# A change to a kernel

A Trainium2 kernel in raw Bass. Each change is traced through the code before it is run; then its result is given, and at the end why.

## The inputs

From the reference program:

~~~python
D_MODEL = 1024
BATCH = 1
SEQ = 512
DEPTH = 2
N_MIXERS = 2
N_RWKV = (DEPTH + 1) // 2
N_CONV = DEPTH // 2
RWKV_HEAD = 64
RWKV_HEADS = D_MODEL // RWKV_HEAD
D_DECAY_LORA = 64
D_AAA_LORA = 64
D_GATE_LORA = 128
N_LERP = 6
LNX_EPS = RWKV_HEAD * 1e-5
CONV_WIDTH = 31
CONV_LN_EPS = 1e-5
N_GROUPS = 4
EXPERTS_PER_GROUP = 8
N_EXPERTS = N_GROUPS * EXPERTS_PER_GROUP
TOP_K = 2
D_EXPERT = D_MODEL // 4
RMS_EPS = 1e-6
kernel_name = "hybrid_rwkv7_conformer_hmoe"
_drawn_inputs = setup_inputs
def setup_inputs(seed: int = 0) -> dict:
    key = jax.random.key(seed)
    ks = iter(jax.random.split(key, 64))
    D, f = D_MODEL, jnp.float32
    def nrm(shape, scale):
        return jax.random.normal(next(ks), shape, f) * scale
    def unif(shape, lo, hi):
        return jax.random.uniform(next(ks), shape, f, lo, hi)
    n_idx = jnp.arange(D, dtype=f) / (D - 1)
    w0_base = -7.0 + 5.0 * n_idx ** 0.9 + 0.5
    inp = {}
    inp["x"] = nrm((BATCH, SEQ, D), 1.0)
    inp["norm1_g"] = 1.0 + nrm((DEPTH, D), 0.02)
    inp["norm2_g"] = 1.0 + nrm((DEPTH, D), 0.02)
    inp["final_g"] = 1.0 + nrm((D,), 0.02)
    R = N_RWKV
    inp["rwkv_mu"] = unif((R, N_LERP, D), 0.0, 1.0)
    inp["rwkv_w_rkv"] = nrm((R, 3, D, D), D ** -0.5)
    inp["rwkv_w0"] = w0_base[None] + nrm((R, D), 0.1)
    inp["rwkv_w1"] = nrm((R, D, D_DECAY_LORA), D ** -0.5)
    inp["rwkv_w2"] = nrm((R, D_DECAY_LORA, D), 0.1 * D_DECAY_LORA ** -0.5)
    inp["rwkv_a0"] = nrm((R, D), 0.1)
    inp["rwkv_a1"] = nrm((R, D, D_AAA_LORA), D ** -0.5)
    inp["rwkv_a2"] = nrm((R, D_AAA_LORA, D), 0.1 * D_AAA_LORA ** -0.5)
    inp["rwkv_g1"] = nrm((R, D, D_GATE_LORA), D ** -0.5)
    inp["rwkv_g2"] = nrm((R, D_GATE_LORA, D), D_GATE_LORA ** -0.5)
    inp["rwkv_k_k"] = 0.85 + nrm((R, D), 0.02)
    inp["rwkv_k_a"] = 1.0 + nrm((R, D), 0.02)
    inp["rwkv_r_k"] = -0.04 + nrm((R, RWKV_HEADS, RWKV_HEAD), 0.02)
    inp["rwkv_ln_g"] = 1.0 + nrm((R, D), 0.02)
    inp["rwkv_ln_b"] = nrm((R, D), 0.02)
    inp["rwkv_w_o"] = nrm((R, D, D), D ** -0.5)
    Cn = N_CONV
    inp["conv_w_pw1"] = nrm((Cn, D, 2 * D), D ** -0.5)
    inp["conv_b_pw1"] = nrm((Cn, 2 * D), 0.02)
    inp["conv_w_dw"] = nrm((Cn, CONV_WIDTH, D), CONV_WIDTH ** -0.5)
    inp["conv_b_dw"] = nrm((Cn, D), 0.02)
    inp["conv_ln_g"] = 1.0 + nrm((Cn, D), 0.02)
    inp["conv_ln_b"] = nrm((Cn, D), 0.02)
    inp["conv_w_pw2"] = nrm((Cn, D, D), D ** -0.5)
    inp["conv_b_pw2"] = nrm((Cn, D), 0.02)
    inp["moe_w_group"] = nrm((DEPTH, D, N_GROUPS), D ** -0.5)
    inp["moe_b_group"] = nrm((DEPTH, N_GROUPS), 0.01)
    inp["moe_w_expert"] = nrm((DEPTH, D, N_EXPERTS), D ** -0.5)
    inp["moe_b_expert"] = nrm((DEPTH, N_EXPERTS), 0.01)
    inp["moe_w_gate"] = nrm((DEPTH, N_EXPERTS, D, D_EXPERT), D ** -0.5)
    inp["moe_w_up"] = nrm((DEPTH, N_EXPERTS, D, D_EXPERT), D ** -0.5)
    inp["moe_w_down"] = nrm((DEPTH, N_EXPERTS, D_EXPERT, D), D_EXPERT ** -0.5)
    return inp
def setup_inputs(seed=0):
    import zlib
    import numpy as np
    out = dict(_drawn_inputs(seed))
    spreads = {}
    factors = {'final_g': 3.004,
     'rwkv_w1': 3.97,
     'rwkv_w2': 3.971,
     'conv_b_pw1': 2.74,
     'conv_ln_b': 2.846,
     'conv_b_pw2': 3.231,
     'moe_b_expert': 2.922}
    for name, (base, spread) in spreads.items():
        noise = np.random.default_rng([zlib.crc32(name.encode()), seed]).standard_normal(out[name].shape)
        drawn = base * np.exp(spread * noise) if base else spread * noise
        out[name] = __import__('jax').numpy.asarray(drawn.astype(out[name].dtype))
    for name, factor in factors.items():
        out[name] = (out[name] * factor).astype(out[name].dtype)
    return out
~~~

## The kernel

This version passes the check below. Parts that the changes do not touch are left out, as marked.

~~~python
import numpy as np
import concourse.bass as bass
from concourse import mybir
from contextlib import ExitStack
D = 1024
T = 512
DEPTH = 2
P = 128
TT = T // P
C = D // P
N_EXP = 32
N_GRP = 4
# ... lines 13 to 29 left out
        self.tensor, self.at = tensor, start
    def take(self, *shape, parts=P):
        n = 1
        for s in shape:
            n *= s
        v = self.tensor[0:parts, self.at:self.at + n]
        self.at += n
        assert self.at <= self.tensor.shape[1], (self.at, self.tensor.shape)
        if len(shape) == 2:
            v = v.rearrange("p (a b) -> p a b", b=shape[1])
        if len(shape) == 3:
            v = v.rearrange("p (a b c) -> p a b c", b=shape[1], c=shape[2])
        return v
class Steps:
    def __init__(self, sem, n=0):
        self.sem, self.n = sem, n
# ... lines 46 to 51 left out
        self.made, self.sem, self.at, self.per_trip = made, sem, at, per_trip
    def by(self, trip):
        return self.per_trip * trip + self.at
    def now(self):
        assert self.made[0] % self.per_trip == self.at - 1, self.at
        self.made[0] += 1
        return self.sem
def signals(sem, n):
    made = [0]
    return [Signal(made, sem, i + 1, n) for i in range(n)]
class Turn:
    def __init__(self, sem, before):
        self.sem, self.before = sem, before
    def by(self, n):
        return self.before + n
def bass_hybrid_rwkv7_conformer_hmoe(nc, a, out):
# ... lines 68 to 75 left out
    with ctx:
        def sb(name, shape, dt=fp32):
            return ctx.enter_context(nc.sbuf_tensor(name, shape, dt))
        def sem(name):
            return ctx.enter_context(nc.semaphore(name))
# ... lines 81 to 83 left out
        ones = sb("ones", [P, P])
        earlier = sb("earlier", [P, P], bf16)
# ... lines 86 to 99 left out
        psum = ctx.enter_context(nc.psum_tensor("psum", [P, 8 * 512], fp32))
        bank = [psum[:, i * 512:(i + 1) * 512] for i in range(8)]
# ... lines 102 to 246 left out
                self.y_ready = sem("y_ready" + s)
# ... lines 248 to 258 left out
        def pool_constants():
            st = pool_consts
            def wait():
                nc.gpsimd.wait_ge(const_step, st.n)
# ... lines 263 to 268 left out
            st.done(nc.gpsimd.affine_select(out=ident[:], in_=ones[:], compare_op=ALU.is_equal, fill=0.0, base=0,
                                            pattern=[[-1, P]], channel_multiplier=1))
            st.done(nc.gpsimd.affine_select(out=earlier[:], in_=ones[:], compare_op=ALU.is_gt, fill=0.0, base=0,
                                            pattern=[[1, P]], channel_multiplier=-1))
# ... lines 273 to 464 left out
        def act_moe_norm(m, mixer, act):
# ... lines 466 to 476 left out
            def columns(t):
                act.wait_ge(m.hnT_in_psum.sem, m.hnT_in_psum.by(t + 1))
                for half in range(2):
                    nc.scalar.copy(m.hnT[:, 4 * half:4 * half + 4, t * P:(t + 1) * P],
                                   bank[NORM_BANKS[t % 2][half]].rearrange("p (c t) -> p c t", t=P)
                                   ).then_inc(m.hnT_ready.sem, 1)
# ... lines 483 to 519 left out
            def step(ins):
                dve.wait_ge(m.route, st.done(ins))
# ... lines 522 to 682 left out
            def step(ins):
                pool.wait_ge(m.factors_coded.sem, st.done(ins))
# ... lines 685 to 752 left out
        def pe_moe(m, pe):
# ... lines 754 to 758 left out
            with pe.Fori(0, rounds) as r:
# ... lines 760 to 762 left out
                def columns(p):
                    pe.wait_ge(m.x_in[p % 2], 16 * (N_PAIRS // 2) * r + 16 * (p // 2 + 1))
                    pe.wait_ge(m.xT_ready, ROWS_A_ROUND * r + (FREE1 + (rows_of(p - 1) if p else 0)))
                    wide = m.x[p % 2].rearrange("p (f c) -> p c f", c=C)
                    for c in range(C):
                        last = nc.tensor.transpose(bank[c // 4][:, (c % 4) * P:(c % 4 + 1) * P], wide[:, c, :], ident[:])
                        if p == 0 and c == C // 2 - 1:
                            last.then_inc(m.xT_in_psum, 1)
                    last.then_inc(m.xT_in_psum, 1)
# ... lines 772 to 892 left out
        def dve_moe(m, dve):
            rounds = load_rounds(m, dve)
            with dve.Fori(0, rounds) as r:
# ... lines 896 to 925 left out
                def gates_of_round():
# ... lines 927 to 930 left out
                    nc.vector.scalar_tensor_tensor(out=m.gate_now, in0=rank, scalar=-float(SLOTS), in1=m.gate_now,
                                                   op0=ALU.is_ge, op1=ALU.mult).then_inc(m.gates_step.sem, 1)
# ... lines 933 to 973 left out
        CH = 64
        HD = 64
        NCH = T // CH
        CP = NCH // 2
        PAIRS = D // P
# ... lines 979 to 981 left out
        class Rwkv:
            def __init__(self):
# ... lines 984 to 1000 left out
                self.hn = [m.take(D) for _ in range(2)]
# ... lines 1002 to 1004 left out
                self.ss, self.rstd = m.take(TT), m.take(TT)
                self.keep = m.take(T)
# ... lines 1007 to 1013 stand in the diff
                self.heads = m.take(P)
                self.head_mean = m.take(P)
# ... lines 1016 to 1022 left out
                lo = Arena(big, 0)
                (self.sig, self.a, self.cum, self.cprev, self.wc, self.winv, self.kraw, self.rraw, self.kk2, self.at,
                 self.kka, self.km, self.kt, self.rt, self.v) = (f.take(T) for _ in range(15))
# ... lines 1026 to 1049 stand in the diff
                (self.squares, self.rstd_step, self.hn_ready, self.hnT_in_psum, self.hnT_ready) = norm_turns(0)
                self.norm_banks = NORM_BANKS
                self.factors = sem("rwkv_factors")
# ... lines 1053 to 1055 left out
                (self.masks_ready, self.vec_in, self.vec_ready, self.lora_in,
                 self.wk_in, self.wr_in, self.wv_in, self.lora2_in, self.g2_in, self.var_read, self.s_ps, self.s_ready, self.pair_done,
                 self.mix_ps, self.mixed) = (sem("rwkv_" + n) for n in (
                    "masks_ready vec_in "
                    "vec_ready lora_in wk_in wr_in wv_in lora2_in g2_in var_read s_ps s_ready pair_done mix_ps "
                    "mixed").split())
                self.mu_in = sem("rwkv_mu_in")
                self.wo_in = [sem(f"rwkv_wo_in{j}") for j in range(PAIRS // 2)]
                self.xx_ready, self.lerped = sem("rwkv_xx_ready"), sem("rwkv_lerped")
# ... lines 1065 to 1090 stand in the diff
        def pe_wait(pe, s, value):
            pe.wait_ge(s, value)
            pe.sem_inc(pe_tick)
        def pool_rwkv_masks(m, pool):
            st = Steps(const_step, pool_consts.n)
            def step(ins):
                pool.wait_ge(const_step, st.done(ins))
            sel = nc.gpsimd.affine_select
# ... lines 1099 to 1103 left out
            for half in range(2):
# ... lines 1105 to 1107 left out
                one = ones[p, 0:CH]
                step(sel(out=m.upper[p, :], in_=one, compare_op=ALU.is_gt, fill=0.0, base=0, pattern=[[1, CH]],
                         channel_multiplier=-1))
                step(sel(out=m.upper_incl[p, :], in_=one, compare_op=ALU.is_ge, fill=0.0, base=0, pattern=[[1, CH]],
                         channel_multiplier=-1))
                step(sel(out=m.eye[p, :], in_=one, compare_op=ALU.is_equal, fill=0.0, base=0, pattern=[[-1, CH]],
                         channel_multiplier=1))
                step(sel(out=m.tmp_mask[p, :], in_=one, compare_op=ALU.is_ge, fill=0.0, base=0,
                         pattern=[[-16, CH // 16], [0, 16]], channel_multiplier=1))
                step(sel(out=m.block16[p, :], in_=m.tmp_mask[p, :], compare_op=ALU.is_ge, fill=0.0, base=15,
                         pattern=[[16, CH // 16], [0, 16]], channel_multiplier=-1))
                step(sel(out=m.u_in[p, :], in_=m.block16[p, :], compare_op=ALU.is_gt, fill=0.0, base=0,
# ... lines 1120 to 1128 stand in the diff
                sp.dma_start(h[:, t, :], a["x"].rearrange("b (t p) d -> (b t) p d", p=P)[t]).then_inc(h_in[t], 16)
            sp.dma_start(m.lora1, a["rwkv_lora1"]).then_inc(m.lora_in, 16)
            sp.dma_start(m.vec[:, W0:KA1, :], a["rwkv_vectors"]).then_inc(m.vec_in, 16)
# ... lines 1132 to 1149 left out
            sp.wait_ge(m.a_ps.sem, m.a_ps.by(0))
            load_lora(1, 1)
            sp.wait_ge(m.v_ps.sem, m.v_ps.by(0))
# ... lines 1153 to 1156 left out
            sp.wait_ge(m.rg_ps.sem, m.rg_ps.by(0))
# ... lines 1158 to 1164 left out
            for q in range(1, PAIRS - 2):
                sp.wait_ge(m.l_ps.sem, m.l_ps.by(q))
                load_v(q + 1)
                sp.wait_ge(m.rg_ps.sem, m.rg_ps.by(q))
# ... lines 1169 to 1175 left out
            sp.wait_ge(m.l_ps.sem, m.l_ps.by(PAIRS - 2))
            load_v(PAIRS - 1)
            sp.wait_ge(m.rg_ps.sem, m.rg_ps.by(PAIRS - 2))
# ... lines 1179 to 1181 left out
            sp.wait_ge(m.z_ps.sem, m.z_ps.by(PAIRS - 1))
# ... lines 1183 to 1218 left out
        def dve_rwkv_opening(m, dve):
# ... lines 1220 to 1234 left out
            def columns(t):
                dve.wait_ge(m.hnT_in_psum.sem, m.hnT_in_psum.by(t + 1))
                for half in range(2):
                    c = slice(4 * half, 4 * half + 4)
                    nc.vector.tensor_tensor(m.hnT[:, c, t * P:(t + 1) * P],
                                            bank[NORM_BANKS[t % 2][half]].rearrange("p (c t) -> p c t", t=P),
                                            m.g_col[:, c].unsqueeze(2).broadcast_to([P, 4, P]), ALU.mult
                                            ).then_inc(m.hnT_ready.sem, 1)
            def difference(t):
# ... lines 1244 to 1247 left out
                nc.vector.tensor_tensor(m.xx[:, :, first:end], m.hnT[:, :, first - 1:end - 1], m.hnT[:, :, first:end],
                                        ALU.subtract).then_inc(m.xx_ready, 1)
# ... lines 1250 to 1326 left out
        def half(i):
            return slice(64 * i, 64 * i + 64)
        def two_banks(i, lo_, n):
            return psum[:, i * 512:(i + 2) * 512].rearrange("p (b n) -> p b n", b=2)[:, :, lo_:lo_ + n]
        def four(x):
            return x.rearrange("p b (c t) -> p b c t", t=CH)
        def flat(x):
            return x.rearrange("p a b c -> p (a b c)") if len(x.shape) == 4 else x.rearrange("p a b -> p (a b)")
# ... lines 1335 to 1342 left out
        def pe_prepare_k(m, pe, q, c0, c1):
            if c0 == 0:
                pe_wait(pe, m.wk_in, 16 * q + 16)
                pe_wait(pe, m.sig_ready.sem, m.sig_ready.by(q))
            last = project(m, 1, m.xk, 0, c0, c1)
            if c1 == C:
                last.then_inc(m.k_ps.now(), 1)
        def pe_prepare_r(m, pe, q, c0, c1):
            if c0 == 0:
                pe_wait(pe, m.wr_in, 16 * q + 16)
                pe_wait(pe, m.a_ready.sem, m.a_ready.by(q))
            last = project(m, 0, m.xr, 1, c0, c1)
            if c1 == C:
                last.then_inc(m.r_ps.now(), 1)
        def head_sums(weights, src, places):
            for hd, late in ((0, 0), (1, 0), (0, 1), (1, 1)):
                b, lo_ = places[hd]
# ... lines 1360 to 1368 left out
        def pe_prepare_norm(m, pe, q):
            pe_wait(pe, m.kk2_ready.sem, m.kk2_ready.by(q))
            head_sums(m.heads, m.kk2, NORM_SUMS).then_inc(m.n2_ps.now(), 1)
        def pe_prepare_v(m, pe, q, c0, c1):
            if c0 == 0:
                pe_wait(pe, m.wv_in, 16 * q + 16)
                pe_wait(pe, m.rraw_ready.sem, m.rraw_ready.by(q))
            last = project(m, 2, m.xv, 1, c0, c1)
            if c1 == C:
                last.then_inc(m.v_ps.now(), 1)
        def act_prepare_sigmoids(m, act, q):
            act.wait_ge(m.pv_ready.sem, m.pv_ready.by(q))
            act.wait_ge(m.w_ps.sem, m.w_ps.by(q))
            nc.scalar.activation(m.sig, bank[0], ACT.Sigmoid, bias=m.pv[:, W0:W0 + 1]).then_inc(m.sig_ready.now(), 1)
            act.wait_ge(m.a_ps.sem, m.a_ps.by(q))
            nc.scalar.activation(m.a, bank[1], ACT.Sigmoid, bias=m.pv[:, A0:A0 + 1]).then_inc(m.a_ready.now(), 1)
        def act_prepare_k(m, act, q):
            act.wait_ge(m.k_ps.sem, m.k_ps.by(q))
            nc.scalar.copy(m.kraw, bank[0]).then_inc(m.kraw_ready.now(), 1)
            nc.scalar.activation(m.kk2, bank[0], ACT.Square, scale=m.pv[:, KK:KK + 1]).then_inc(m.kk2_ready.now(), 1)
        def act_prepare_r(m, act, q):
            act.wait_ge(m.r_ps.sem, m.r_ps.by(q))
# ... lines 1391 to 1402 left out
        def act_prepare_v(m, act, q):
            act.wait_ge(m.v_ps.sem, m.v_ps.by(q))
            nc.scalar.copy(m.v, bank[1]).then_inc(m.v_ready.now(), 1)
        TTn, STT, TS = nc.vector.tensor_tensor, nc.vector.scalar_tensor_tensor, nc.vector.tensor_scalar
# ... lines 1407 to 1412 left out
        def dve_prepare_decays(m, dve, q):
# ... lines 1414 to 1416 left out
            TTn(m.cprev, m.cum, m.sig, ALU.subtract).then_inc(m.cprev_ready.now(), 1)
        def dve_prepare_k(m, dve, q):
# ... lines 1419 to 1421 left out
            TTn(m.k2, m.kraw, m.km, ALU.mult).then_inc(m.k2_ready.now(), 1)
        def dve_prepare_norm(m, dve, q):
            dve_wait(dve, q, m.n2_ps)
# ... lines 1425 to 1427 left out
        def dve_prepare_rest(m, dve, q):
            dve_wait(dve, q, m.k2_ready, m.winv_ready)
            TTn(m.kt, m.k2, m.winv, ALU.mult).then_inc(m.kt_ready.now(), 1)
# ... lines 1431 to 1435 left out
            TTn(m.kka, m.kkn, m.a, ALU.mult).then_inc(m.kka_ready.now(), 1)
            dve_wait(dve, q, m.kka_ready)
            TTn(m.bt, m.kka, m.winv, ALU.mult).then_inc(m.bt_ready.now(), 1)
            dve_wait(dve, q, m.rraw_ready, m.wc_ready)
            TTn(m.rt, m.rraw, m.wc, ALU.mult).then_inc(m.rt_ready.now(), 1)
# ... lines 1441 to 1446 left out
        def pe_rwkv_pair(m, pe, q, more, before):
            nq, p = q + 1, q - 1
            def wait(*results):
                for s in results:
                    pe_wait(pe, s.sem, s.by(q))
            def mix_first(nh, c0, c1):
                for c in range(c0, c1):
                    pe.wait_ge(m.wo_in[c // 2], 16)
                    pe.wait_ge(m.pair_done, c + 1)
                    mix_add(m.yg, m.wo[:, c], 0, c, nh)
# ... lines 1457 to 1469 left out
            def product(lhs, rhs, b, lo_, crossed):
                for hd, cp, par in quadrants():
                    c = slice((2 * cp + par) * CH, (2 * cp + par + 1) * CH)
                    last = nc.tensor.matmul(
                        bank[b + hd][half(par ^ (hd & crossed)), lo_ + cp * CH:lo_ + (cp + 1) * CH],
                        lhs[half(hd), c], rhs[half(hd), c], start=True, stop=True)
                return last
            def crossing(lhs, rhs, b, lo_, wide, crossed):
                for cp in range(CP):
                    for hd in range(2):
# ... lines 1480 to 1492 stand in the diff
                return lambda hd, cp, par: x[half(par ^ hd), cp, hd * HD:(hd + 1) * HD]
            wait(m.rk_ready)
# ... lines 1495 to 1497 left out
            wait(m.v_ready)
# ... lines 1499 to 1502 left out
            if more:
                if before:
                    pe_wait(pe, m.g_ready.sem, m.g_ready.by(p))
                pe_prepare_low_rank(m, pe, nq)
            wait(m.btt_ready, m.ktt_ready)
            product(m.bt, m.at, 4, 0, 1)
            product(m.at, m.bt, 4, 256, 1).then_inc(m.l_ps.now(), 1)
            wait(m.vt_ready)
# ... lines 1511 to 1517 stand in the diff
            crossing(swapped(m.ld), swapped(m.ud), 4, 0, CH, 0)
            crossing(swapped(m.ud), swapped(m.ld), 4, 256, CH, 0).then_inc(m.l2_ps.now(), 1)
            if before:
# ... lines 1521 to 1527 stand in the diff
            crossing(mat(m.l2), mat(m.u2), 4, 0, CH, 1)
            crossing(mat(m.u2), mat(m.l2), 4, 256, CH, 1).then_inc(m.l4_ps.now(), 1)
            wait(m.l2_plus, m.v1_ready, m.bv_ready)
            crossing(mat(m.l2p), mat(m.v1), 6, 0, CH, 1).then_inc(m.v2_ps.now(), 1)
# ... lines 1532 to 1538 stand in the diff
            wait(m.u4_ready, m.l4_plus, m.v2_ready)
# ... lines 1540 to 1582 stand in the diff
                if (cp, par) != first_chunk:
                    nc.tensor.matmul(bank[2 + par][half(hd), cp * CH:(cp + 1) * CH], m.wz[half(par), hd, cp, 0:CH],
                                     m.mrb[half(par), hd, cp, :], start=True, stop=True)
# ... lines 1586 to 1591 left out
            last.then_inc(m.rg_ps.now(), 1)
            def add_to(b, lhs, rhs, first, unused=()):
                for hd, cp, par in quadrants():
                    if (cp, par) in unused:
                        continue
                    last = nc.tensor.matmul(bank[b + par][half(hd), cp * CH:(cp + 1) * CH], lhs(hd, cp, par),
                                            rhs(hd, cp, par), start=(first and cp == 0),
                                            stop=(not first and (cp, par) == first_chunk), skip_group_check=True)
                return last
            def z_of(hd, cp, par):
# ... lines 1602 to 1609 stand in the diff
                add_to(6, z_of, mat(m.mrb), True)
                outputs_from_values()
            fill = {0: 2, 1: 3, 3: 4, 4: 5, 6: 6}
            wait(m.gi_ready, m.s0_ps)
# ... lines 1614 to 1630 left out
            wait(m.rh_ready, m.z_ps)
# ... lines 1632 to 1637 left out
            last.then_inc(m.y_ps.now(), 1)
# ... lines 1639 to 1642 left out
        def act_moment_square(m, act, p):
            act.wait_ge(m.y_ready.sem, m.y_ready.by(p))
# ... lines 1645 to 1652 left out
        def act_rwkv_pair(m, act, q, more, before):
            nq, p = q + 1, q - 1
            def take(s, dst, src, done):
                act.wait_ge(s.sem, s.by(q))
                nc.scalar.copy(dst, src).then_inc(done.now(), 1)
# ... lines 1658 to 1664 left out
            if more:
                act_prepare_sigmoids(m, act, nq)
                nc.scalar.preload_act_table_set("natural_log_exp_and_others")
            if before:
                act.wait_ge(m.bv_ready.sem, m.bv_ready.by(q))
# ... lines 1670 to 1689 stand in the diff
                act_prepare_norm(m, act, nq)
                take(m.g_ps, m.g, bank[0], m.g_ready)
            for c in range(NCH - 1):
                cp, par = c // 2, c % 2
                if c == 0:
                    act.wait_ge(m.s0_ps.sem, m.s0_ps.by(q))
# ... lines 1696 to 1701 left out
            act.wait_ge(m.y_ps.sem, m.y_ps.by(q))
            nc.scalar.copy(m.y.rearrange("p (c b t) -> p b c t", b=2, t=CH),
                           two_banks(6, 0, 256).rearrange("p b (c t) -> p b c t", t=CH)).then_inc(m.y_ready.now(), 1)
# ... lines 1705 to 1709 left out
        def dve_moment_out(m, dve, p):
            dve_wait(dve, p, m.yrstd)
            TTn(m.yc, m.y, m.yr, ALU.mult).then_inc(m.yn1_ready.now(), 1)
# ... lines 1713 to 1716 left out
            TTn(m.yg[:, bass.ds(p, 1), :].rearrange("p o t -> p (o t)"), m.yc, m.c1, ALU.add).then_inc(m.pair_done, 1)
        def dve_rwkv_pair(m, dve, q, more, before):
            nq, p = q + 1, q - 1
            def w(*results):
                dve_wait(dve, q, *results)
            w(m.wc_ready)
            if before:
                dve_wait(dve, p, m.y_ready)
# ... lines 1725 to 1736 left out
            for bonus, p_, t in straightened(BONUSES):
                last = TTn(m.bv[p_, t], bonus, m.v[p_, t], ALU.mult)
            last.then_inc(m.bv_ready.now(), 1)
# ... lines 1740 to 1749 stand in the diff
            w(m.masked_l)
            diagonal = m.eye.unsqueeze(1).broadcast_to([P, CP, CH])
            TTn(m.v1[:, 0], m.ud[:, 0], diagonal, ALU.add)
            for par in range(2):
                last = TTn(m.v1[half(par), 1], m.ud[half(1 - par), 1], diagonal[half(1 - par)], ALU.add)
# ... lines 1755 to 1758 left out
            TTn(m.mrb, four(two_banks(6, 256, 256)), mask(m.upper_incl), ALU.mult).then_inc(m.masked_ub.now(), 1)
            w(m.l2_ready)
            TTn(m.l2p, m.l2, mask(m.eye), ALU.add).then_inc(m.l2_plus.now(), 1)
# ... lines 1762 to 1764 left out
            TTn(m.l4p, m.l4, mask(m.eye), ALU.add).then_inc(m.l4_plus.now(), 1)
            w(m.v2_ps)
            nc.vector.tensor_copy(m.v2, four(two_banks(6, 0, 256))).then_inc(m.v2_ready.now(), 1)
            if more:
                dve_prepare_k(m, dve, nq)
            w(m.l8_ps)
# ... lines 1771 to 1784 stand in the diff
            TTn(m.gi, four(two_banks(2, 256, 256)), mask(m.eye), ALU.add).then_inc(m.gi_ready.now(), 1)
            TTn(m.rh, four(two_banks(2, 0, 256)), m.rt.rearrange("p (c b t) -> p b c t", b=2, t=CH),
                ALU.add).then_inc(m.rh_ready.now(), 1)
            if more:
                w(m.rh_ready)
                dve_prepare_rest(m, dve, nq)
            nc.vector.tensor_copy(m.pt, m.vec[:, LNG:LNB + 1, bass.ds(q, 1)].rearrange("p n o -> p (n o)")
                                  ).then_inc(m.pt_ready.now(), 1)
            w(m.pt_ready, m.g_ready, m.bv_ready)
            STT(out=m.c1, in0=m.bv, scalar=m.pt[:, 1:2], in1=m.g, op0=ALU.add, op1=ALU.mult).then_inc(m.c1_ready.now(), 1)
# ... lines 1795 to 1803 left out
        def pe_mix_out(m, pe, src, wts, src_ready, after, begun=0, at_chunk=None, second=0):
# ... lines 1805 to 1830 left out
        def dve_mix(m, dve, t):
            dve.wait_ge(m.mix_ps, t + 1)
            b = 4 * (t % 2)
            nc.vector.tensor_tensor(h[:, t, :], psum[:, b * 512:(b + 2) * 512], h[:, t, :], ALU.add).then_inc(m.mixed, 1)
# ... lines 1835 to 1840 left out
        def pe_rwkv(m, pe):
            pe_rwkv_hidden(m, pe)
            pe_rwkv_hidden_gate(m, pe, 0, C // 2)
            pe.wait_ge(m.masks_ready, 1)
# ... lines 1845 to 1847 left out
            for c in range(C):
                pe.wait_ge(m.lerped, lerped(2, c))
                pe_prepare_k(m, pe, 0, c, c + 1)
# ... lines 1851 to 1857 stand in the diff
            pe_rwkv_pair(m, pe, 0, True, False)
            for q in range(1, PAIRS - 1):
                pe_rwkv_pair(m, pe, q, True, True)
            pe_rwkv_pair(m, pe, PAIRS - 1, False, True)
            pe_mix_out(m, pe, m.yg, [m.wo[:, c] for c in range(C)], m.pair_done, moe[0], begun=PAIRS - 1)
# ... lines 1863 to 1875 left out
        def dve_rwkv(m, dve):
# ... lines 1877 to 1888 left out
            dve.wait_ge(m.masks_ready, 1)
# ... lines 1890 to 1924 left out
        class Conv:
            def __init__(self):
# ... lines 1927 to 1968 left out
                self.product_ready = Turn(rw.hw_ha_in_psum.sem, 2)
                self.pool_tap = Turn(rw.yn1_ready.sem, 2 * PAIRS)
# ... lines 1971 to 1980 left out
        moe[0].factor_ready, moe[1].factor_ready = Turn(rw.lora2_in, 2 * 16 * PAIRS), Turn(rw.g_ready.sem, PAIRS)
# ... lines 1982 to 2151 left out
        def dve_conv(m, dve):
# ... lines 2153 to 2208 left out
            def centre(n, q):
                nc.vector.tensor_tensor(m.co[:, q, part(n)], m.co[:, q, part(n)], bank[3][:, part(n)],
                                        ALU.subtract).then_inc(m.centred, 1)
# ... lines 2212 to 2236 left out
        block = ctx.enter_context(nc.Block())
# ... lines 2238 to 2266 left out
        def _(sp):
# ... lines 2268 to 2270 left out
            sp.wait_ge(rw.pair_done, PAIRS)
# ... lines 2272 to 2278 left out
            sp.wait_ge(rw.mix_freed.sem, rw.mix_freed.by(1))
            sp_load_down(moe[0], sp, 0)
            sp.wait_ge(rw.mix_freed.sem, rw.mix_freed.by(2))
# ... lines 2282 to 2318 left out
        @block.gpsimd
        def _(pool):
# ... lines 2321 to 2326 stand in the diff
        @block.scalar
        def _(act):
            act_rwkv(rw, act)
            for m, mixer in ((moe[0], rw), (moe[1], cv)):
# ... lines 2331 to 2337 left out
        def _(dve):
# ... lines 2339 to 2347 left out
        def _(pe):
# ... lines 2349 to 2359 left out
def _laid_out(np, inputs):
    one = {n: inputs[n][0] for n in ("rwkv_mu", "rwkv_w_rkv", "rwkv_w0", "rwkv_a0", "rwkv_k_k", "rwkv_k_a", "rwkv_r_k",
# ... lines 2362 to 2396 left out
~~~

## The check

Each version is built for the chip and then run in the instruction-level simulator with its race detector on. The run must end, and the outputs must be finite and agree with the reference within bounds. A version can fail by a data race, a semaphore race, a deadlock, NaN or inf, wrong values, a read of memory that it has not written, or a refusal by the build. The simulator fills memory that was never written with NaN and refuses most reads of bytes that still belong to an earlier tile.

## Change 1, to the kernel above

~~~diff
--- before.py
+++ after.py
@@ -1007,7 +1007,8 @@
                 self.upper = m.take(CH)
                 self.upper_incl = m.take(CH)
                 self.u_in = m.take(CH)
-                self.l_in, self.l_out = m.take(CH), m.take(CH)
+                self.l_in, self.u_out, self.l_far = (m.take(CH) for _ in range(3))
+                self.l_mid = m.take(CP * CH // 2)
                 self.eye = m.take(CH)
                 self.block16 = m.take(CH)
                 self.tmp_mask = m.take(CH)
@@ -1026,24 +1027,24 @@
                 self.wprev, self.rs, self.kkn = self.cprev, self.kk2, self.kk2
                 self.bt, self.k2, self.rk = self.kka, self.km, self.sig
                 self.g, self.bv = f.take(T), f.take(T)
-                (self.ud, self.ld, self.lo_, self.mrb, self.lak, self.mrk, self.lv,
+                (self.ud, self.ld, self.uo, self.mrb, self.lak, self.mrk, self.lv,
                  self.gi) = (lo.take(2, CP, CH) for _ in range(8))
                 dead = Arena(big, hn_at)
                 (self.att, self.btt, self.ktt, self.vt) = (dead.take(CP, P) for _ in range(4))
-                self.dr, self.x1 = (dead.take(2, CP, 2 * CH) for _ in range(2))
-                self.wz = self.dr
+                self.wz, self.x1 = (dead.take(2, CP, 2 * CH) for _ in range(2))
                 (self.v1, self.u2, self.l2, self.u4, self.v2, self.l4) = (f.take(2, CP, CH) for _ in range(6))
-                self.v4, self.l8p, self.dt, self.mm, self.mt, self.m2p = (self.v1, self.u2, self.u4, self.l2, self.v2,
-                                                                          self.l4)
+                self.v4, self.l8p, self.dt, self.d = self.v1, self.u2, self.u4, self.l2
+                self.dt_moved = self.l8p[:, 0]
+                self.p32, self.p64 = self.l4, self.v2
                 self.rh = self.x1.rearrange("p h c t -> p (h c t)")[:, 0:T].rearrange(
                     "p (b c t) -> p b c t", b=2, t=CH)
-                self.l2p = self.mmp = self.gi
+                self.l2p = self.gi
                 self.l4p = self.ud
                 self.st = f.take(NCH, HD)
                 self.c1 = f.take(T)
                 assert f.at <= own_region
-                self.yc = self.dr.rearrange("p h c t -> p (h c t)")[:, 0:T]
-                self.y = self.dr.rearrange("p h c t -> p (h c t)")[:, T:2 * T]
+                self.yc = self.wz.rearrange("p h c t -> p (h c t)")[:, 0:T]
+                self.y = self.wz.rearrange("p h c t -> p (h c t)")[:, T:2 * T]
                 self.ysq = self.gi.rearrange("p b c t -> p (b c t)")
                 self.yr = self.x1.rearrange("p h c t -> p (h c t)")[:, T:2 * T]
                 self.wo = big[:, C * T:C * T + PAIRS * D].rearrange("p (q d) -> p q d", d=D)
@@ -1065,26 +1066,28 @@
                 (self.hw_ha_in_psum, self.hg_in_psum) = signals(sem("rwkv_hidden_in_psum"), 2)
                 self.lora1_scaled = sem("rwkv_lora1_scaled")
                 (self.hw_ready, self.ha_ready, self.hg_ready) = signals(sem("rwkv_hidden"), 3)
-                (self.w_ps, self.a_ps, self.k_ps, self.r_ps, self.n2_ps, self.v_ps) = signals(sem("rwkv_prepared_tensor"), 6)
+                (self.w_ps, self.a_ps, self.k_ps, self.n2_ps, self.r_ps, self.v_ps) = signals(sem("rwkv_prepared_tensor"), 6)
                 (self.sig_ready, self.a_ready, self.kraw_ready, self.kk2_ready, self.rraw_ready, self.wc_ready,
                  self.winv_ready, self.wprev_ready, self.ln_ready, self.rs_ready, self.v_ready) = signals(sem("rwkv_prepared_scalar"), 11)
                 (self.pv_ready, self.cum_ready, self.cprev_ready, self.km_ready, self.k2_ready, self.n2_ready,
                  self.kt_ready, self.kkn_ready, self.at_ready, self.kka_ready, self.bt_ready, self.rt_ready,
                  self.rk_ready) = signals(sem("rwkv_prepared_vector"), 13)
                 (self.abt_ps, self.ktt_ps, self.vt_ps, self.bonus_ps, self.l_ps, self.lk_ps, self.l2_ps, self.ub_ps,
-                 self.l4_ps, self.v2_ps, self.lv_ps, self.v4_ps, self.l8_ps, self.dt_ps, self.mm_ps, self.mt_ps,
-                 self.dr_ps, self.m2_ps, self.x1_ps, self.wz_ps, self.rg_ps, self.s0_ps,
-                 self.z_ps, self.y_ps) = signals(sem("rwkv_tensor_results"), 24)
+                 self.l4_ps, self.v2_ps, self.lv_ps, self.v4_ps, self.l8_ps, self.d_ps, self.dt_ps, self.p32_ps,
+                 self.d32_ps, self.dt32_ps, self.p64_ps, self.dt64_ps, self.wz_ps, self.rg_ps, self.s0_ps,
+                 self.z_ps, self.y_ps) = signals(sem("rwkv_tensor_results"), 25)
                 (self.g_ps, self.var_ps) = signals(sem("rwkv_gate_and_moments_in_psum"), 2)
                 (self.g_ready,) = signals(sem("rwkv_gate"), 1)
                 (self.att_ready, self.btt_ready, self.ktt_ready, self.l2_ready, self.u2_ready, self.l4_ready,
-                 self.u4_ready, self.lv_ready, self.v4_ready, self.mm_ready, self.dr_ready, self.x1_ready,
-                 self.wz1_ready, self.y_ready) = signals(sem("rwkv_scalar_results"), 14)
+                 self.u4_ready, self.lv_ready, self.v4_ready, self.d_ready,
+                 self.wz1_ready, self.y_ready) = signals(sem("rwkv_scalar_results"), 12)
                 (self.ysq_ready, self.yrstd) = signals(sem("rwkv_moments_scalar"), 2)
                 (self.wend_ready, self.bv_ready, self.masked_l, self.masked_lk, self.v1_ready,
-                 self.masked_ub, self.l2_plus, self.l4_plus, self.v2_ready, self.l8_plus, self.dt_ready, self.mt_ready,
-                 self.mm_plus, self.m2_plus, self.wz0_ready, self.gi_ready, self.rh_ready, self.pt_ready,
-                 self.c1_ready) = signals(sem("rwkv_vector_results"), 19)
+                 self.masked_ub, self.l2_plus, self.l4_plus, self.v2_ready, self.l8_plus, self.dt_ready,
+                 self.dt_moved_ready, self.p32_ready, self.d32_ready, self.dt32_ready, self.dt32_moved_ready,
+                 self.p64_ready, self.dt64_ready, self.wz0_ready, self.gi_ready, self.rh_ready, self.pt_ready,
+                 self.c1_ready) = signals(sem("rwkv_vector_results"), 23)
+                self.cleared = sem("rwkv_cleared")
                 (self.yn1_ready, self.yn2_ready) = signals(sem("rwkv_normed_vector"), 2)
                 (self.vsum_ready, self.vt_ready) = signals(sem("rwkv_centred_values"), 2)
         rw = Rwkv()
@@ -1120,9 +1123,21 @@
                          pattern=[[1, CH]], channel_multiplier=-1))
                 step(sel(out=m.l_in[p, :], in_=m.block16[p, :], compare_op=ALU.is_gt, fill=0.0, base=0,
                          pattern=[[-1, CH]], channel_multiplier=1))
-                step(sel(out=m.l_out[p, :], in_=one, compare_op=ALU.is_gt, fill=0.0, base=0, pattern=[[-1, CH]],
-                         channel_multiplier=1))
-            nc.gpsimd.tensor_tensor(m.l_out, m.l_out, m.l_in, ALU.subtract).then_inc(m.masks_ready, 1)
+                step(sel(out=m.u_out[p, :], in_=one, compare_op=ALU.is_ge, fill=0.0, base=-1,
+                         pattern=[[16, CH // 16], [0, 16]], channel_multiplier=-1))
+                pairs_of_blocks = [[0, CP], [-32, CH // 32], [0, 16]]
+                step(sel(out=m.l_mid[p, :], in_=ones[p, :], compare_op=ALU.is_ge, fill=0.0, base=-16,
+                         pattern=pairs_of_blocks, channel_multiplier=1))
+                step(sel(out=m.l_far[p, :], in_=one, compare_op=ALU.is_ge, fill=0.0, base=-32,
+                         pattern=[[0, CH]], channel_multiplier=1))
+                step(sel(out=m.l_mid[p, :], in_=m.l_mid[p, :], compare_op=ALU.is_ge, fill=0.0, base=31,
+                         pattern=[[0, CP], [32, CH // 32], [0, 16]], channel_multiplier=-1))
+            nc.gpsimd.memset(m.tmp_mask, 0.0).then_inc(m.masks_ready, 1)
+        def pool_rwkv(m, pool):
+            for q in range(PAIRS):
+                pool.wait_ge(m.l8_ps.sem, m.l8_ps.by(q))
+                nc.gpsimd.memset(m.p32.rearrange("p h c t -> p (h c t)"), 0.0)
+                nc.gpsimd.memset(m.p64.rearrange("p h c t -> p (h c t)"), 0.0).then_inc(m.cleared, 1)
         def sp_rwkv(m, sp):
             i = 0
             for t in range(TT):
@@ -1480,13 +1495,20 @@
                         for par in range(2):
                             w = rhs(hd, cp, par)
                             at = cp * wide + lo_
-                            last = nc.tensor.matmul(bank[b + hd][half(par ^ (hd & crossed)), at:at + w.shape[1]],
-                                                    lhs(hd, cp, par), w, start=True, stop=True)
+                            n = w.shape[1] if len(w.shape) == 2 else w.shape[1] * w.shape[2]
+                            to = bank[b + hd][half(par ^ (hd & crossed)), at:at + n]
+                            if len(w.shape) == 3:
+                                to = to.rearrange("p (b n) -> p b n", b=w.shape[1])
+                            last = nc.tensor.matmul(to, lhs(hd, cp, par), w, start=True, stop=True)
                 return last
             def mat(x):
                 return lambda hd, cp, par: x[half(par), hd, cp, :]
             def swapped(x):
                 return lambda hd, cp, par: x[half(par ^ hd), hd, cp, :]
+            def moved_dt(hd, cp, par):
+                return m.dt_moved[half(par), cp, :] if hd else m.dt[half(par), 0, cp, :]
+            def columns(x, late, block):
+                return lambda hd, cp, par: x(hd, cp, par).rearrange("p (b x n) -> p b x n", x=2, n=block)[:, :, late]
             def tok(x):
                 return lambda hd, cp, par: x[half(par), cp, hd * HD:(hd + 1) * HD]
             def swapped_tok(x):
@@ -1511,7 +1533,7 @@
             product(m.kt, m.at, 2, 0, 0)
             product(m.kt, m.rt, 2, 256, 0).then_inc(m.lk_ps.now(), 1)
             if more:
-                pe_prepare_k(m, pe, nq, 0, 4)
+                pe_prepare_k(m, pe, nq, 0, 3)
             else:
                 mix_first(1, 0, 1)
             wait(m.masked_l)
@@ -1521,7 +1543,7 @@
                 pe_wait(pe, m.var_read, q)
             product(m.bt, m.rt, 6, 256, 0).then_inc(m.ub_ps.now(), 1)
             if more:
-                pe_prepare_k(m, pe, nq, 4, C)
+                pe_prepare_k(m, pe, nq, 3, 6)
             else:
                 mix_first(1, 1, 3)
             wait(m.l2_ready, m.u2_ready)
@@ -1532,7 +1554,7 @@
             wait(m.masked_lk)
             crossing(mat(m.lak), tok(m.vt), 2, 0, CH, 1).then_inc(m.lv_ps.now(), 1)
             if more:
-                pe_prepare_r(m, pe, nq, 0, 2)
+                pe_prepare_k(m, pe, nq, 6, C)
             else:
                 gate()
                 mix_first(1, 3, 4)
@@ -1540,43 +1562,49 @@
             crossing(swapped(m.l4p), swapped(m.v2), 4, 0, CH, 0).then_inc(m.v4_ps.now(), 1)
             crossing(swapped(m.u4), swapped(m.l4), 6, 0, CH, 0).then_inc(m.l8_ps.now(), 1)
             if more:
-                pe_prepare_r(m, pe, nq, 2, 4)
+                pe_prepare_r(m, pe, nq, 0, 2)
             else:
                 mix_first(1, 4, 5)
             wait(m.v4_ready, m.l8_plus)
+            crossing(mat(m.v4), mat(m.l8p), 4, 256, CH, 1).then_inc(m.d_ps.now(), 1)
             crossing(mat(m.l8p), mat(m.v4), 4, 0, CH, 1).then_inc(m.dt_ps.now(), 1)
+            if more:
+                pe_prepare_r(m, pe, nq, 2, 4)
+            else:
+                mix_first(1, 5, 6)
+            wait(m.d_ready, m.lv_ready)
+            crossing(swapped(m.uo), columns(swapped(m.d), 0, 16), 2, 0, CH // 2, 0).then_inc(m.p32_ps.now(), 1)
             if more:
                 pe_prepare_r(m, pe, nq, 4, 6)
             else:
-                mix_first(1, 5, 6)
-            wait(m.dt_ready, m.lv_ready)
-            crossing(swapped(m.lo_), swapped(m.dt), 2, 0, CH, 0).then_inc(m.mm_ps.now(), 1)
-            crossing(swapped(m.dt), swapped(m.lo_), 4, 0, CH, 0).then_inc(m.mt_ps.now(), 1)
-            crossing(swapped(m.dt), swapped_tok(m.att), 6, 0, 2 * CH, 0)
-            crossing(swapped(m.dt), swapped(m.lv), 6, CH, 2 * CH, 0).then_inc(m.dr_ps.now(), 1)
+                mix_first(1, 6, PAIRS - 1)
+            wait(m.p32_ready, m.dt_moved_ready)
+            crossing(moved_dt, columns(mat(m.p32), 0, 16), 6, 0, CH // 2, 1).then_inc(m.d32_ps.now(), 1)
+            crossing(mat(m.p32), columns(moved_dt, 1, 16), 6, 256, CH // 2, 1).then_inc(m.dt32_ps.now(), 1)
             if more:
+                pe_prepare_norm(m, pe, nq)
                 pe_prepare_r(m, pe, nq, 6, C)
             else:
-                mix_first(1, 6, PAIRS - 1)
                 wait(m.g_ready)
                 mix_first(0, 0, 1)
-            wait(m.mt_ready, m.mm_ready)
-            crossing(mat(m.mt), mat(m.mm), 2, 0, CH, 1).then_inc(m.m2_ps.now(), 1)
-            wait(m.dr_ready, m.mm_plus)
-            crossing(mat(m.mmp), mat(m.dr), 4, 0, 2 * CH, 1).then_inc(m.x1_ps.now(), 1)
-            if more:
-                wait(m.m2_plus)
-                pe_prepare_norm(m, pe, nq)
-                pe_prepare_v(m, pe, nq, 0, 1)
-            else:
-                mix_first(0, 1, 2)
-            wait(m.m2_plus, m.x1_ready)
-            crossing(swapped(m.m2p), swapped(m.x1), 6, 0, 2 * CH, 0).then_inc(m.wz_ps.now(), 1)
+            wait(m.d32_ready)
+            crossing(swapped(m.uo), columns(swapped(m.d), 0, 32), 4, 256, CH // 2, 0).then_inc(m.p64_ps.now(), 1)
             if more:
                 pe_wait(pe, m.n2_ready.sem, m.n2_ready.by(nq))
                 gate()
             else:
+                mix_first(0, 1, 2)
+            wait(m.p64_ready, m.dt32_moved_ready)
+            crossing(mat(m.p64), columns(moved_dt, 1, 32), 4, 0, CH // 2, 1).then_inc(m.dt64_ps.now(), 1)
+            if more:
+                pe_prepare_v(m, pe, nq, 0, 1)
+            else:
                 mix_first(0, 2, 3)
+            wait(m.dt64_ready)
+            crossing(swapped(m.dt), swapped_tok(m.att), 6, 0, 2 * CH, 0)
+            crossing(swapped(m.dt), swapped(m.lv), 6, CH, 2 * CH, 0).then_inc(m.wz_ps.now(), 1)
+            if more:
+                pe_prepare_v(m, pe, nq, 1, 2)
             wait(m.wz0_ready, m.wz1_ready)
             first_chunk, last_chunk = (0, 0), (CP - 1, 1)
             for hd, cp, par in quadrants():
@@ -1602,8 +1630,6 @@
                 return m.wz[half(par), hd, cp, CH:2 * CH]
             def outputs_from_values():
                 add_to(6, tok(m.vt), mat(m.mrk), False).then_inc(m.z_ps.now(), 1)
-            if more:
-                pe_prepare_v(m, pe, nq, 1, 2)
             add_to(4, tok(m.btt), z_of, True, unused=(last_chunk,))
             add_to(4, tok(m.ktt), tok(m.vt), False, unused=(last_chunk,)).then_inc(m.s0_ps.now(), 1)
             if not more:
@@ -1670,20 +1696,18 @@
                 act_moment_rstd(m, act, p, VARIANCES)
             take(m.l2_ps, m.l2, four(two_banks(4, 256, 256)), m.l2_ready)
             take(m.l2_ps, m.u2, four(two_banks(4, 0, 256)), m.u2_ready)
-            if more:
-                act_prepare_k(m, act, nq)
             take(m.l4_ps, m.l4, four(two_banks(4, 256, 256)), m.l4_ready)
             take(m.l4_ps, m.u4, four(two_banks(4, 0, 256)), m.u4_ready)
             take(m.lv_ps, m.lv, four(two_banks(2, 0, 256)), m.lv_ready)
+            if more:
+                act_prepare_k(m, act, nq)
             take(m.v4_ps, m.v4, four(two_banks(4, 0, 256)), m.v4_ready)
             if not more:
                 act.wait_ge(m.pair_done, q)
                 take(m.g_ps, m.g, bank[0], m.g_ready)
-            take(m.mm_ps, m.mm, four(two_banks(2, 0, 256)), m.mm_ready)
-            take(m.dr_ps, flat(m.dr), psum[:, 6 * 512:8 * 512], m.dr_ready)
+            take(m.d_ps, m.d, four(two_banks(4, 256, 256)), m.d_ready)
             if more:
                 act_prepare_r(m, act, nq)
-            take(m.x1_ps, flat(m.x1), psum[:, 4 * 512:6 * 512], m.x1_ready)
             take(m.wz_ps, m.wz[:, 1].rearrange("p c t -> p (c t)"), bank[7], m.wz1_ready)
             if more:
                 act_prepare_decays(m, act, nq)
@@ -1740,10 +1764,9 @@
             def mask(x):
                 return x.unsqueeze(1).unsqueeze(1).broadcast_to([P, 2, CP, CH])
             w(m.l_ps)
-            lb = four(two_banks(4, 256, 256))
             TTn(m.ud, four(two_banks(4, 0, 256)), mask(m.u_in), ALU.mult)
-            TTn(m.ld, lb, mask(m.l_in), ALU.mult)
-            TTn(m.lo_, lb, mask(m.l_out), ALU.mult).then_inc(m.masked_l.now(), 1)
+            TTn(m.ld, four(two_banks(4, 256, 256)), mask(m.l_in), ALU.mult)
+            TTn(m.uo, four(two_banks(4, 0, 256)), mask(m.u_out), ALU.mult).then_inc(m.masked_l.now(), 1)
             w(m.lk_ps)
             TTn(m.lak, four(two_banks(2, 0, 256)), mask(m.upper), ALU.mult)
             TTn(m.mrk, four(two_banks(2, 256, 256)), mask(m.upper_incl), ALU.mult).then_inc(m.masked_lk.now(), 1)
@@ -1771,14 +1794,36 @@
             TTn(m.l8p, four(two_banks(6, 0, 256)), mask(m.eye), ALU.add).then_inc(m.l8_plus.now(), 1)
             w(m.dt_ps)
             nc.vector.tensor_copy(m.dt, four(two_banks(4, 0, 256))).then_inc(m.dt_ready.now(), 1)
-            w(m.mt_ps)
-            nc.vector.tensor_copy(m.mt, four(two_banks(4, 0, 256))).then_inc(m.mt_ready.now(), 1)
-            w(m.mm_ready)
-            TTn(m.mmp, m.mm, mask(m.eye), ALU.add).then_inc(m.mm_plus.now(), 1)
-            w(m.m2_ps)
-            TTn(m.m2p, four(two_banks(2, 0, 256)), mask(m.eye), ALU.add).then_inc(m.m2_plus.now(), 1)
+            for par in range(2):
+                last = nc.vector.tensor_copy(m.dt_moved[half(par)],
+                                             bank[5][half(1 - par), 0:256].rearrange("p (c t) -> p c t", t=CH))
+            last.then_inc(m.dt_moved_ready.now(), 1)
+            def blocks(x, late, block):
+                return x.rearrange("p h c (b x n) -> p h (c b) x n", x=2, n=block)[:, :, :, late]
+            def half_columns(i, lo_, block):
+                return two_banks(i, lo_, 128).rearrange("p h (c n) -> p h c n", n=block)
+            def sibling(mask_):
+                return mask_.unsqueeze(1).broadcast_to([P, 2] + list(mask_.shape[1:]))
+            w(m.p32_ps)
+            dve.wait_ge(m.cleared, q + 1)
+            TTn(blocks(m.p32, 0, 16), half_columns(2, 0, 16), sibling(m.l_mid.rearrange("p (c n) -> p c n", n=16)), ALU.mult).then_inc(m.p32_ready.now(), 1)
+            w(m.d32_ps, m.d_ready)
+            d32 = blocks(m.d, 0, 16)
+            TTn(d32, half_columns(6, 0, 16), d32, ALU.add).then_inc(m.d32_ready.now(), 1)
+            w(m.dt32_ps, m.dt_ready)
+            dt32 = blocks(m.dt, 1, 16)
+            TTn(dt32, half_columns(6, 256, 16), dt32, ALU.add).then_inc(m.dt32_ready.now(), 1)
+            w(m.dt32_ready)
+            for par in range(2):
+                last = nc.vector.tensor_copy(m.dt_moved[half(par), :, 32:64], m.dt[half(1 - par), 1, :, 32:64])
+            last.then_inc(m.dt32_moved_ready.now(), 1)
             if more:
                 dve_prepare_norm(m, dve, nq)
+            w(m.p64_ps)
+            TTn(blocks(m.p64, 0, 32), half_columns(4, 256, 32), sibling(m.l_far[:, 0:32].unsqueeze(1).broadcast_to([P, CP, 32])), ALU.mult).then_inc(m.p64_ready.now(), 1)
+            w(m.dt64_ps)
+            dt64 = blocks(m.dt, 1, 32)
+            TTn(dt64, half_columns(4, 0, 32), dt64, ALU.add).then_inc(m.dt64_ready.now(), 1)
             w(m.wz_ps)
             nc.vector.tensor_copy(m.wz[:, 0].rearrange("p c t -> p (c t)"), bank[6]).then_inc(m.wz0_ready.now(), 1)
             w(m.rg_ps)
@@ -1851,7 +1896,8 @@
             for c in range(C):
                 pe.wait_ge(m.lerped, lerped(0, c))
                 pe_prepare_r(m, pe, 0, c, c + 1)
-            pe_prepare_norm(m, pe, 0)
+                if c == C // 2:
+                    pe_prepare_norm(m, pe, 0)
             for c in range(C):
                 pe.wait_ge(m.lerped, lerped(3, c))
                 pe_prepare_v(m, pe, 0, c, c + 1)
@@ -2321,6 +2367,7 @@
             pool_constants()
             pool.wait_ge(consts_ready, 2)
             pool_rwkv_masks(rw, pool)
+            pool_rwkv(rw, pool)
             rounds = pool_moe(moe[0], rw, pool)
             pool_conv(cv, pool, rounds)
             pool_moe(moe[1], cv, pool)
~~~

### Trace

1. Hunks, in order.
   - 1007: mask `l_out` goes; `u_out`, `l_far` and the 128-wide `l_mid` arrive.
   - 1026: aliases change. `d` is on `l2`, `dt_moved` on half of `l8p`, `p32` on `l4`, `p64` on `v2`; `wz` takes the place of `dr`.
   - 1065: signal lists are rewritten, with 25, 12 and 23 names; `n2_ps` moves before `r_ps`; `cleared` is new.
   - 1120: Pool masks change, and `pool_rwkv` clears `p32` and `p64`.
   - 1480: `crossing` takes 3-D right operands; `moved_dt` and `columns` are new.
   - 1511 to 1532: the K projection splits 0-3, 3-6, 6-8.
   - 1540: the squaring chain becomes block doubling: d and dt in banks 4/5, p32 in 2/3, d32 and dt32 in 6/7, p64 and dt64 in 4/5, wz in 6/7.
   - 1602: a piece of the V projection moves earlier.
   - 1670: ACT takes K later and takes `d`.
   - 1740 and 1771: DVE masks, adds and moves blocks.
   - 1851: norm of pair 0 moves inside the R loop.
   - 2321: Pool runs `pool_rwkv`.

2. Do signal counts and orders hold? Tensor results run ..., `l8_ps` 13, `d_ps` 14, `dt_ps` 15, p32 16, d32 17, dt32 18, p64 19, dt64 20, wz 21, ..., y 25, as PE issues them. Vector results run dt 11, moved 12, p32 13, d32 14, dt32 15, dt32_moved 16, p64 17, dt64 18, wz0 19, ..., c1 23, as DVE issues them. Scalar results have v4 9, d 10, wz1 11, y 12. In a pair, `pe_prepare_norm` precedes `pe_prepare_r(m, pe, nq, 6, C)`, so n2 comes before r. For pair 0, norm at c=4 precedes r's signal at c=7. The assertions in `now()` are met.

3. Masks. `l_mid` keeps row i with i-16-32b>=0 and 31-i+32b>=0, thus rows 32b+16 to 32b+31. `u_out` keeps 16*block-i-1>=0, rows of strictly earlier 16-blocks. `l_far` keeps i>=32. The patterns cover 4*2*16=128, 4*16=64 and 64 elements, matching their outputs. Each select goes through `step`, which waits for it before the in-place one. `masks_ready` then follows all of them.

4. Do the doubling layouts and shapes agree?
   - `crossing(swapped(m.uo), columns(swapped(m.d), 0, 16), 2, 0, CH // 2, 0)` takes [64,2,16] columns, writes 32 columns at cp*32, and lands in the `mat` layout.
   - DVE reads [P,2,8,16] from 128 columns, and the mask and `blocks` have that shape too.
   - d32 is dt transposed times p32, and dt32 is p32 transposed times dt. Both use `crossed`=1, so they land swapped, as `d` and `dt` are.
   - For hd=1, `moved_dt` reads `dt_moved[half(par)]`, copied from `bank[5][half(1 - par), 0:256]`, exactly where hd=1 was put.
   - At block 32 there is one 32-column piece per cp, giving [P,2,4,32] throughout.
   
   Left and right operands of each new product start at the same half. The algebra D21 = D22 L21 D11 is realised at 32 and at 64, and wz then uses the full inverse.

5. Who writes the untouched halves of `p32` and `p64`? Pool memsets both after `l8_ps.by(q)`. PE had waited `u4_ready`, `l4_plus` and `v2_ready`, so the ACT and DVE accesses to l4 and v2 are finished, and PE's v4 and l8 reads precede the signal. DVE waits `m.cleared, q + 1` before filling; values are 1 at q=0, 4 at q=3 and 8 at q=7. The first memset carries no increment, but each Q7 core starts its share of the second only after its share of the first. Next-trip writers of l4 and v2 follow PE waits on `p32_ready` and `p64_ready`. This is ordered.

6. Other aliases. `dt_moved` overwrites `l8p[:, 0]` only after `dt_ps`, when both products reading l8p are done. `d` overwrites l2 after l4 and l2p used it. `d32` is added after `p32_ps`; `dt32` after `dt32_ps`; `dt64` after `dt64_ps`. PE's wz waits `dt64_ready`. These SBUF accesses are ordered.

7. Is there a deadlock from the moved projections? For q=0, PE signals K after lv and before waiting for v2. ACT takes lv, K, v4, d, then R. DVE makes v2, prepares K, then l8p. PE signals n2, finishes R, waits `d32_ready`, issues p64, then waits `n2_ready`. DVE does d32, dt32, the move and the norm before waiting `p64_ps`. PE's later V wait is on ACT's rraw, after R was signalled. No cycle appears at a middle pair. At q=7 the norm and projections drop out and the mix pieces keep their order. `NORM_SUMS` is defined in left-out lines.

8. PSUM by bank, in issue order. May another engine read a bank while PE still writes it? PE issues:
   `crossing(mat(m.v4), mat(m.l8p), 4, 256, CH, 1).then_inc(m.d_ps.now(), 1)`
   `crossing(mat(m.l8p), mat(m.v4), 4, 0, CH, 1).then_inc(m.dt_ps.now(), 1)`
   Both fill banks 4 and 5, at columns 256:512 and 0:256, over both partition halves. No wait stands between them.
   
   ACT runs `take(m.d_ps, m.d, four(two_banks(4, 256, 256)), m.d_ready)`. It is released by the first product alone and reads all partitions of banks 4 and 5. The second product has 16 matmuls going into those same banks. At q=0 ACT has finished `v4`, because PE waited `v4_ready` before d; ACT is therefore at this wait when `d_ps` fires. Nothing orders its read against the dt writes.
   
   The columns differ, but the Trainium skill's PSUM page says accesses by two engines to one bank and quadrant collide even at disjoint columns, and that guarding must be by bank and quadrant.

9. The same pair gives a second conflict. After `dt_ps`, DVE copies columns 0:256 of banks 4 and 5 while ACT's `d` copy may still run. DVE does not wait `d_ready` until `w(m.d32_ps, m.d_ready)`. That page counts reads against reads too.

10. Banks 6 and 7 repeat the fault: d32 at 0:128 signals `d32_ps`, then dt32 is written at 256:384 without a wait. DVE, waiting at `w(m.d32_ps, m.d_ready)`, reads `half_columns(6, 0, 16)` from the same banks. By contrast, the l2 and u2 products in banks 4/5 signal once after both, and wz is divided between ACT and DVE by whole bank (7 and 6).

11. The remaining bank reuse is guarded. p32 in bank 2 follows `lv_ready`; p64 in bank 4 follows `d_ready`, `dt_moved_ready` and `d32_ready`; dt64 follows `p64_ready`; wz in 6/7 follows `dt64_ready`. SBUF growth is 192 words (768 bytes) per partition, and the arena total cannot be formed.

12. The algebra, clearing, signal orders and waits hold. The first fault met is ACT reading banks 4/5 on `d_ps` while PE writes dt there, in pair 0, on the natural schedule; the DVE read of d32 follows later. The doubt is whether the detector judges PSUM by bank or only by bytes. By bytes, the traced columns are disjoint and the version would pass. The forecast is a PSUM bank conflict.

Verdict before the run: it fails with a data race (chance of passing: 30 in 100).

### Result

The version failed with a data race.

~~~text
PsumBankConflict: PSUM bank conflict (core 0): Activation READ(psum) and the earlier PE WRITE(psum) both use PSUM bank 4, partitions 0-31, and nothing orders them: the earlier instruction is PE instruction #395 and engine Activation is only synchronized with PE instructions through #382.
Prior Instruction I-7316 :  PE Matmult out=[dt.float32@psum_set+2240:[[4096, 64], [1, 64]]] in=[dt.float32@big_set+35483:[[47680, 64], [1, 64]], dt.float32@big_set+35995:[[47680, 64], [1, 64]]] start_tensor_calc=True stop_tensor_calc=True tile_size=(64, 64) tile_position=(0, 0) 
Current Instruction I-2490 : ACT TensorCopy wait:S[rwkv_tensor_results]>=14 out=[dt.float32@big_set+36315:[[47680, 128], [1, 512]]] in=[dt.float32@psum_set+2304:[[4096, 128], [512, 2], [1, 256]]]  update:S[rwkv_scalar_results]++1
~~~

## Trying a fix

Step 8 found this. The Activation read at 2304 with wait 14 is the `d` take of bank 4, columns 256:512; PE #395 writes column 192, thirteen matmuls after #382, inside the dt product. Steps 9 and 10 name the companion conflicts, mended too by waiting for both products and separating the readers.

~~~diff
--- before.py
+++ after.py
@@ -1706,5 +1706,5 @@
                 act.wait_ge(m.pair_done, q)
                 take(m.g_ps, m.g, bank[0], m.g_ready)
-            take(m.d_ps, m.d, four(two_banks(4, 256, 256)), m.d_ready)
+            take(m.dt_ps, m.d, four(two_banks(4, 256, 256)), m.d_ready)
             if more:
                 act_prepare_r(m, act, nq)
@@ -1793,5 +1793,5 @@
             w(m.l8_ps)
             TTn(m.l8p, four(two_banks(6, 0, 256)), mask(m.eye), ALU.add).then_inc(m.l8_plus.now(), 1)
-            w(m.dt_ps)
+            w(m.dt_ps, m.d_ready)
             nc.vector.tensor_copy(m.dt, four(two_banks(4, 0, 256))).then_inc(m.dt_ready.now(), 1)
             for par in range(2):
@@ -1808,5 +1808,5 @@
             dve.wait_ge(m.cleared, q + 1)
             TTn(blocks(m.p32, 0, 16), half_columns(2, 0, 16), sibling(m.l_mid.rearrange("p (c n) -> p c n", n=16)), ALU.mult).then_inc(m.p32_ready.now(), 1)
-            w(m.d32_ps, m.d_ready)
+            w(m.dt32_ps, m.d_ready)
             d32 = blocks(m.d, 0, 16)
             TTn(d32, half_columns(6, 0, 16), d32, ALU.add).then_inc(m.d32_ready.now(), 1)
~~~

ACT now reads banks 4 and 5 after dt, DVE copies dt after ACT has finished, and DVE reads banks 6 and 7 after dt32. No signal count or space changes. The moved waits close no cycle: dt and dt32 need neither `d_ready` nor `d32_ready`, and ACT needs nothing from the delayed DVE copy. The remaining risk is a hidden fault in the Pool clears, the left-out bank places or the block algebra. Chance of passing: 82 in 100.

The patched version passed the check.

The run confirms that the three edits together remove the reported conflict, not that each was needed; the patched version was not run on a chip. The patch cures the fault but gives up the overlap of ACT's `d` copy with the dt product and DVE's dt copy, and of the d32 add with dt32. Giving the two products separate bank pairs would be another way. The forecast errs on dt32: `wait(m.d_ready, m.lv_ready)` precedes p32, so dt32 needs `d_ready`. It also says too much of ACT: the `d` take needs nothing from the delayed DVE copy, but the later take of R does, because `wait(m.p32_ready, m.dt_moved_ready)` precedes PE's last piece of R. Neither closes a cycle, since ACT's `d` take waits only for `dt_ps` and comes before R.

## Why change 1 failed

The deciding rule is the one that step 8 takes from the Trainium skill's PSUM page, and the detector applies it: unordered accesses by two engines to one bank and quadrant conflict. That page measures TensorE writes against ScalarE reads as an error with wrong data even at disjoint columns, so an overlap in time on a chip can spoil what ACT reads. Before the change, mm, mt and dr had separate bank pairs, and dr's two products signalled once.

The trace in hindsight. The forecast before the first run was right. Step 8 decided it, naming both the PE pair and the ACT read that the message reports.

The result settles step 12's doubt: the detector judges by bank, since the reported columns are disjoint. The faults of steps 9 and 10 were never reported by a run, because the first conflict stopped the failing version and the patched version orders all of them. The signal counts of step 2 were met, since the assertions in `now()` run while the kernel is built and the failing version reached the simulator. The values from the masks and algebra of steps 3 and 4 are not tested by the failing run; the patched version passes with them unchanged. Step 7 left `NORM_SUMS` to unprinted lines.

To carry over. When two matmul products share a PSUM bank and quadrant and the first signals its own reader, check that the reader waits for the second product too, or that the second product waits for the reader. Two readers on different engines need an order as well. Disjoint columns do not protect; different banks or different quadrants do.
